# A change to a kernel

A Trainium2 kernel in raw Bass. Each change is traced through the code before it is run; then its result is given, and at the end why.

## The inputs

From the reference program:

~~~python
D_MODEL = 1024
BATCH = 1
SEQ = 512
DEPTH = 1
DSA_HEADS = 8
DSA_HEAD_DIM = 64
DSA_WIDTH = DSA_HEADS * DSA_HEAD_DIM
IDX_HEADS = 8
IDX_DIM = 64
TOPK_MAX = 256
Q_BLOCK = 128
ROPE_THETA = 10000.0
GDN_HEADS = 8
GDN_DK = 64
GDN_DV = 64
GDN_QK_WIDTH = GDN_HEADS * GDN_DK
GDN_V_WIDTH = GDN_HEADS * GDN_DV
CONV_WIDTH = 4
CONV_CH = 2 * GDN_QK_WIDTH + GDN_V_WIDTH
CHUNK = 64
N_GROUPS = 4
EXPERTS_PER_GROUP = 4
N_EXPERTS = N_GROUPS * EXPERTS_PER_GROUP
TOP_K_IN_GROUP = 2
D_EXPERT = 256
NORM_EPS = 1e-6
SPLIT_SIZES = (DSA_WIDTH, DSA_WIDTH, DSA_WIDTH, IDX_HEADS * IDX_DIM, IDX_DIM, IDX_HEADS,
               GDN_QK_WIDTH, GDN_QK_WIDTH, GDN_V_WIDTH, GDN_V_WIDTH, GDN_HEADS, GDN_HEADS,
               D_MODEL, D_MODEL)
D_IN = sum(SPLIT_SIZES)
kernel_name = "hybrid_dsa_gdn_hmoe_block"
_drawn_inputs = setup_inputs
def setup_inputs(seed: int = 0) -> dict:
    key = jax.random.key(seed)
    ks = jax.random.split(key, 26)
    f32 = jnp.float32
    L, D = DEPTH, D_MODEL
    def nrm(k, shape, scale):
        return jax.random.normal(k, shape, f32) * scale
    dt = jax.random.uniform(ks[9], (L, GDN_HEADS), f32, 0.001, 0.1)
    return {
        "x": nrm(ks[0], (BATCH, SEQ, D), 1.0),
        "c": nrm(ks[1], (BATCH, D), 1.0),
        "positions": jnp.tile(jnp.arange(SEQ, dtype=jnp.int32)[None], (BATCH, 1)),
        "w_ada": nrm(ks[2], (L, D, 6 * D), 0.25 * D ** -0.5),
        "b_ada": nrm(ks[3], (L, 6 * D), 0.01),
        "mix_norm_pre": 1.0 + nrm(ks[4], (L, D), 0.02),
        "mix_norm_post": 1.0 + nrm(ks[5], (L, D), 0.02),
        "w_in": nrm(ks[6], (L, D, D_IN), D ** -0.5),
        "conv_w": nrm(ks[7], (L, CONV_WIDTH, CONV_CH), CONV_WIDTH ** -0.5),
        "a_log": jnp.log(jax.random.uniform(ks[8], (L, GDN_HEADS), f32, 1.0, 16.0)),
        "dt_bias": dt + jnp.log(-jnp.expm1(-dt)),
        "gdn_norm": 1.0 + nrm(ks[10], (L, GDN_DV), 0.02),
        "w_branch_dsa": nrm(ks[11], (L, DSA_WIDTH, D), DSA_WIDTH ** -0.5),
        "w_branch_gdn": nrm(ks[12], (L, GDN_V_WIDTH, D), GDN_V_WIDTH ** -0.5),
        "w_out": nrm(ks[13], (L, D, D), D ** -0.5),
        "ffn_norm_pre": 1.0 + nrm(ks[14], (L, D), 0.02),
        "ffn_norm_post": 1.0 + nrm(ks[15], (L, D), 0.02),
        "w_router_group": nrm(ks[16], (L, D, N_GROUPS), D ** -0.5),
        "b_router_group": nrm(ks[17], (L, N_GROUPS), 0.01),
        "w_router_expert": nrm(ks[18], (L, D, N_EXPERTS), D ** -0.5),
        "b_router_expert": nrm(ks[19], (L, N_EXPERTS), 0.01),
        "w_expert_gate": nrm(ks[20], (L, N_EXPERTS, D, D_EXPERT), D ** -0.5),
        "w_expert_up": nrm(ks[21], (L, N_EXPERTS, D, D_EXPERT), D ** -0.5),
        "w_expert_down": nrm(ks[22], (L, N_EXPERTS, D_EXPERT, D), D_EXPERT ** -0.5),
    }
def setup_inputs(seed=0):
    import zlib
    import numpy as np
    out = dict(_drawn_inputs(seed))
    spreads = {}
    factors = {'mix_norm_pre': 3.607,
     'mix_norm_post': 6.695,
     'gdn_norm': 6.878,
     'ffn_norm_post': 8.0,
     'b_router_group': 6.336,
     'b_router_expert': 7.885}
    for name, (base, spread) in spreads.items():
        noise = np.random.default_rng([zlib.crc32(name.encode()), seed]).standard_normal(out[name].shape)
        drawn = base * np.exp(spread * noise) if base else spread * noise
        out[name] = __import__('jax').numpy.asarray(drawn.astype(out[name].dtype))
    for name, factor in factors.items():
        out[name] = (out[name] * factor).astype(out[name].dtype)
    return out
~~~

## The kernel

This version passes the check below. Parts that the changes do not touch are left out, as marked.

~~~python
from contextlib import ExitStack
import numpy as np
import concourse.bass as bass
from concourse import mybir
from concourse.alu_op_type import AluOpType as ALU
F32 = mybir.dt.float32
I32 = mybir.dt.int32
ACT = mybir.ActivationFunctionType
AX = mybir.AxisListType
P = 128
D, T = 1024, 512
KD, TB = D // P, T // P
H, DH = 8, 64
HW = H * DH
NKEEP = 128
NEG = -1e30
FAR = -3e38
# ... lines 18 to 23 stand in the diff
C_IW = C_IK + DH
C_GQ = C_IW + H
C_Z = C_GQ + 3 * HW
C_B = C_Z + HW
C_GA = C_B + 2 * H
C_GB = C_GA + D
# ... lines 30 to 36 stand in the diff
    i = np.arange(P)
    sq = np.zeros((P, N_SQ, P), np.float32)
    sq[:, M_ID] = np.eye(P)
    sq[:, M_UPPER] = i[:, None] <= i[None, :]
# ... lines 41 to 48 left out
    col = np.zeros((P, N_COL), np.float32)
    half = DH // 2
    freq = np.float32(10000.0) ** (-np.arange(0, DH, 2, dtype=np.float32) / np.float32(DH))
    col[:, K_FREQ] = freq[i % half]
    col[:, K_SIGN] = np.where(i % DH < half, -1, 1)
    col[:, K_HALFPI] = np.pi / 2
# ... lines 55 to 60 stand in the diff
def plan_products():
    plan = [(("rows",), "v")]
    for n in range(4):
# ... lines 64 to 66 left out
    for n, it in enumerate(seq):
# ... lines 68 to 102 left out
    for n in range(len(todo) + 2):
# ... lines 104 to 107 left out
        if n >= 2:
            plan.append((("pv",) + todo[n - 2], "v"))
    plan += [(("ot", k, f), "av"[k]) for k in range(2) for f in range(4)]
    for f in range(KD):
# ... lines 112 to 118 stand in the diff
    PLAN = plan_products()
    ORDER = {name: n for n, (name, _) in enumerate(PLAN)}
    TURN, seen = {}, {"v": 0, "a": 0}
# ... lines 122 to 124 left out
    with ExitStack() as ctx:
        def sb(name, shape, dt=F32):
            return ctx.enter_context(nc.sbuf_tensor(name, shape, dt))
        def sem(name):
            return ctx.enter_context(nc.semaphore(name))
        sq = sb("sq", [P, N_SQ, P])
        col = sb("col", [P, N_COL])
        rows = sb("rows", [N_ROWS, P])
        cols = sb("cols", [P, N_ROWS])
        mod = sb("mod", [P, 32])
        modrow = sb("modrow", [1, 2, 512])
        acol = sb("acol", [P, 2, KD])
# ... lines 137 to 143 stand in the diff
        XN = sb("XN", [P, TB, D])
        HT = sb("HT", [P, KD, T])
        QKI = sb("QKI", [P, 12, T])
        KI = sb("KI", [P, T])
        V = sb("V", [P, TB, HW])
        C = sb("C", [P, 12, T])
        SZ = sb("SZ", [P, TB, HW])
        W = sb("W", [P, 3, KD, 512])
        AR = sb("AR", [P, 2, KD, 256])
        g1p = sb("g1p", [P, D])
        g2p = sb("g2p", [P, D])
        IS = sb("IS", [P, 1152])
        IW = sb("IW", [P, 1152])
        sc = sb("sc", [P, 16, 32])
        st = sb("st", [P, 40])
        S = sb("S", [P, 4, DH])
        small = sb("small", [P, TB, 24])
        ps = [ctx.enter_context(nc.psum_tensor(f"ps{n}", [P, 512], F32)) for n in range(BANKS)]
        ident = sq[:, M_ID, :]
        QT, KT, IQ = QKI[:, 0:4, :], QKI[:, 4:8, :], QKI[:, 8:12, :]
# ... lines 164 to 167 left out
        Xf = X[:, :, :].rearrange("p a n -> p (a n)")
        ARf = AR[:, :, :, :].rearrange("p a k n -> p (a k n)")
        raw = IS[:, 0:1024].rearrange("p (a n) -> p a n", n=512)
        acc = V
        consts_in, rows_in, x_in, pos_in, bias_in, small_sem = (sem(n) for n in (
            "consts_in", "rows_in", "x_in", "pos_in", "bias_in", "small_sem"))
        post1_in, post2_in = sem("post1_in"), sem("post2_in")
        weights_in = [sem(f"weights_in{n}") for n in range(3)]
        ada_in = [sem(f"ada_in{n}") for n in range(2)]
# ... lines 177 to 189 stand in the diff
        def product_ready(eng, name):
            eng.wait_ge(product_done, ORDER[name] + 1)
        def took(name, ins):
            who, turn = TURN[name]
            ins.then_inc(vector_took if who == "v" else scalar_took, 1)
# ... lines 195 to 201 left out
        WREADY = {}
# ... lines 203 to 209 left out
        def weights_ready(eng, name):
            slot, v = WREADY[name]
            eng.wait_ge(weights_in[slot], v)
# ... lines 213 to 225 stand in the diff
            def ada(n):
                for k in (2 * n, 2 * n + 1):
                    if k >= 2:
                        sp.wait_ge(ada_used, k - 1)
                    sp.dma_start(AR[:, k % 2], w_ada.rearrange("(k p) n -> p k n", p=P)[:, :, 256 * k:256 * k + 256])\
                      .then_inc(ada_in[k % 2], 16)
            def weights(name):
                i = WAT[name]
                if i >= 3:
                    sp.wait_ge(weights_used, i - 2)
                dst, done = wslot(name), weights_in[i % 3]
# ... lines 237 to 264 left out
            ada(11)
            for name in WBLOCKS[WAT["ga0"]:]:
                weights(name)
# ... lines 268 to 335 stand in the diff
            def link(ins):
                done[0] += 1
                ins.then_inc(pool_step, 1)
# ... lines 339 to 346 stand in the diff
                if n >= 2:
                    pool.wait_ge(s["rope_set"], n - 1)
                pool.tensor_tensor(ropeT[:, n % 2, :], raw[:, n % 2, :], cosT, ALU.mult).then_inc(s["cos_part"], 1)
            for c in range(TB):
# ... lines 351 to 359 left out
                    pool.tensor_tensor(heads(A["KBG"]), of_group(KTOK[:, c, :], g),
                                       scal("nbgc", c, g).unsqueeze(2).to_broadcast([P, 4, DH]), ALU.mult)\
                        .then_inc(s["g_operands"], 1)
                    pool.tensor_tensor(heads(A["VB"]), of_group(VTOK[:, c, :], g),
                                       scal("beta", c, g).unsqueeze(2).to_broadcast([P, 4, DH]), ALU.mult)\
# ... lines 365 to 368 left out
                    pool.tensor_tensor(heads(A["KDEC"]), of_group(KTOK[:, c, :], g),
                                       heads(A["E1"])[:, :, P - 1:P].to_broadcast([P, 4, DH]), ALU.mult)\
                        .then_inc(s["kd_set"], 1)
                    pool.wait_ge(s["kd_set"], u + 1)
                    pool.tensor_tensor(heads(A["E1"]), heads(A["E1"]),
                                       sq[:, M_UPPER, :].unsqueeze(1).to_broadcast([P, 4, P]), ALU.mult)\
                        .then_inc(s["decay_masked"], 1)
                    link(pool.tensor_tensor(heads(A["E2"]), heads(A["E2"]),
                                            sq[:, M_LOWER, :].unsqueeze(1).to_broadcast([P, 4, P]), ALU.mult))
                    pool.tensor_tensor(heads(A["E2"]), heads(A["E2"]),
                                       scal("beta", c, g).unsqueeze(2).to_broadcast([P, 4, P]), ALU.mult)\
                        .then_inc(s["decay_masked"], 1)
                for g in range(2):
                    A = G[g]
                    pool.wait_ge(s["l_set"], 2 * c + g + 1)
                    link(pool.tensor_tensor(heads(A["LM"]), heads(A["E2"]),
                                            sq[:, M_LEVEL, :].unsqueeze(1).to_broadcast([P, 4, P]), ALU.mult))
                    pool.tensor_tensor(heads(A["XL"]), ident.unsqueeze(1).to_broadcast([P, 4, P]), heads(A["LM"]),
                                       ALU.subtract).then_inc(s["x0_set"], 1)
                for lv in range(1, LEVELS):
                    for g in range(2):
# ... lines 390 to 392 left out
                        else:
                            pool.wait_ge(product_done, ORDER[("Y", c, lv - 1, g)] + 1)
# ... lines 395 to 400 stand in the diff
            def link(ins):
                done[0] += 1
                ins.then_inc(scalar_step, 1)
                act.wait_ge(scalar_step, done[0])
# ... lines 405 to 409 left out
            act.dma_start(sq[:, :, :], sq_c.rearrange("p (a n) -> p a n", n=P)).then_inc(consts_in, 16)
            act.dma_start(col[:, :], col_c).then_inc(consts_in, 16)
            act.dma_start(HT[:, 0, :].bitcast(I32), bc(positions, T)).then_inc(pos_in, 16)
# ... lines 413 to 608 left out
            for t in range(TB):
                act.activation(SZ[:, 2:4, :].rearrange("p a n -> p (a n)"), X[:, t, :], ACT.Square,
                               accum_out=ssq[:, t:t + 1]).then_inc(s["mse_done"], 1)
                act.wait_ge(s["mse_done"], t + 1)
            act.activation(rstd, ssq, ACT.Sqrt, bias=col[:, K_EPS:K_EPS + 1], scale=1.0 / D).then_inc(s["mse_root"], 1)
            act.wait_ge(s["xn2_done"], 1)
            for t in range(TB):
                act.activation(XN[:, t, :], X[:, t, :], ACT.Copy, scale=rstd[:, t:t + 1]).then_inc(s["xn_done"], 1)
            for f in range(1, KD, 2):
                name = ("h2", f)
                product_ready(act, name)
                took(name, act.activation(HT[:, f, :], bank(name), ACT.Identity, scale=acol[:, 1, f:f + 1],
                                          bias=mod[:, 16 + f:17 + f]))
            act.wait_ge(s["route_exp"], 1)
# ... lines 623 to 638 stand in the diff
        @block.vector
        def _(dve):
            done = [0]
            def link(ins):
                done[0] += 1
                ins.then_inc(vector_step, 1)
                dve.wait_ge(vector_step, done[0])
            def own(name):
                dve.wait_ge(vector_took, TURN[name][1])
# ... lines 648 to 681 left out
                dve.sem_inc(s["ada_summed"], 1)
# ... lines 683 to 760 left out
            link(dve.tensor_tensor(t3("t3"), small[:, :, 16:24], small_in[:, 92:100].unsqueeze(1).to_broadcast([P, TB, H]),
                                   ALU.add))
            dve.scalar_tensor_tensor(GSC["t0"], GSC["t3"], -1.0, GSC["t3"], ALU.mult, ALU.max).then_inc(s["gate_e"], 1)
            dve.wait_ge(s["gate_exp"], 3)
            link(dve.tensor_scalar(GSC["beta"], GSC["beta"], 1.0, None, ALU.add))
            dve.reciprocal(GSC["beta"], GSC["beta"]).then_inc(s["beg_set"], 1)
            dve.wait_ge(s["gate_ln"], 1)
            link(dve.scalar_tensor_tensor(GSC["t3"], GSC["t3"], 0.0, GSC["t2"], ALU.max, ALU.add))
# ... lines 769 to 771 left out
            took(("gc",), dve.tensor_copy(GSC["gc"], bank(("gc",))[:, 0:32]))
# ... lines 773 to 776 left out
            dve.scalar_tensor_tensor(GSC["nbgc"], GSC["beta"], -1.0, GSC["egc"], ALU.mult, ALU.mult)\
               .then_inc(s["beg_set"], 1)
            link(dve.tensor_scalar(t3("wsc"), small[:, :, 0:8], (H * DH) ** -0.5, None, ALU.mult))
# ... lines 780 to 813 left out
                    dve.tensor_copy(heads(A["LM"]), scal("g", c_, g).unsqueeze(2).to_broadcast([P, 4, P]))\
                       .then_inc(s["diff_set"], 1)
                    product_ready(dve, name)
                    link(dve.tensor_tensor(heads(A["D"]), heads(bank(name)),
                                           scal("gc", c_, g).unsqueeze(2).to_broadcast([P, 4, P]), ALU.subtract))
                    dve.tensor_scalar(A["XU"], A["D"], 0.0, None, ALU.min).then_inc(s["clip_set"], 1)
                    dve.tensor_scalar(A["XL"], A["D"], 0.0, None, ALU.max).then_inc(s["clip_set"], 1)
                    dve.wait_ge(scalar_took, TURN[name][1])
                    rw = slice(64 * g, 64 * g + 64)
                    dve.tensor_tensor(heads(A["QG"])[rw], C[rw, 0:4, c_ * P:(c_ + 1) * P], heads(A["EG"])[rw], ALU.mult)\
# ... lines 824 to 843 left out
                        took(name, dve.tensor_copy(A["D"], bank(name)))
# ... lines 845 to 847 left out
                        took(name, dve.tensor_tensor(A["XL"], A["XL"], bank(name), ALU.subtract))
# ... lines 849 to 851 left out
                    took(name, dve.tensor_copy(A["VN"], bank(name)[:, 0:256]))
# ... lines 853 to 859 left out
                        link(dve.tensor_tensor(S[rw], S[rw], heads(A["EG"])[rw, :, P - 1:P].to_broadcast([64, 4, DH]),
                                               ALU.mult))
# ... lines 862 to 900 left out
            dve.tensor_reduce(GSC["osum"], V[:, :, :].rearrange("p t (h n) -> p (t h) n", n=DH), AX.X, ALU.add)\
# ... lines 902 to 904 left out
            link(dve.tensor_tensor(o4, o4, GSC["orr"].unsqueeze(2).to_broadcast([P, 32, DH]), ALU.mult))
# ... lines 906 to 937 left out
                dve.tensor_tensor(X[:, t, :], X[:, t, :], YS[:, t, :], ALU.add).then_inc(s["x1_done"], 1)
# ... lines 939 to 946 left out
            R = IS[:, 128:1024].rearrange("p (a t n) -> p a t n", t=TB, n=16)
            def b4(ap):
                return ap.unsqueeze(2).to_broadcast([P, TB, 4])
# ... lines 950 to 952 left out
            took(("router",), dve.tensor_tensor(RL, bank(("router",))[:, 0:128].rearrange(
                "p (t n) -> p t n", n=32)[:, :, 0:20], small_in[:, 0:20].unsqueeze(1).to_broadcast([P, TB, 20]), ALU.add))
# ... lines 955 to 964 left out
            dve.tensor_tensor(GSC["t1"][:, 0:16].rearrange("p (t n) -> p t n", n=4), gl, b4(sv(0)), ALU.subtract)\
# ... lines 966 to 975 left out
            dve.tensor_tensor(GSC["t0"][:, 0:4], sv(4), sv(2), ALU.subtract).then_inc(s["route_exp"], 1)
            dve.wait_ge(s["gate_exp"], 5)
            gs = GSC["t2"][:, 0:16].rearrange("p (t n) -> p t n", n=4)
            link(dve.tensor_reduce(sv(6), gs, AX.X, ALU.add))
            link(dve.tensor_scalar(sv(7), GSC["t3"][:, 0:4], 1.0, None, ALU.add))
# ... lines 981 to 1019 stand in the diff
            def begin(name):
                n = at[0]
                assert PLAN[n][0] == name, (PLAN[n], name)
                if n >= BANKS:
                    who, turn = TURN[PLAN[n - BANKS][0]]
                    pe.wait_ge(vector_took if who == "v" else scalar_took, turn)
                return ps[n % BANKS]
            def end(ins):
                ins.then_inc(product_done, 1)
                at[0] += 1
            def mm(o, a, b, first=True, last=True):
                return pe.matmul(o, a, b, start=first, stop=last)
            def taken(name):
                who, turn = TURN[name]
                pe.wait_ge(vector_took if who == "v" else scalar_took, turn)
            def four_transposes(name, src):
                b = begin(name)
                for k in range(4):
                    ins = pe.transpose(b[:, k * P:(k + 1) * P], src(k), ident)
                end(ins)
            def ada(n, k):
# ... lines 1041 to 1047 stand in the diff
                for j in range(4):
                    ins = mm(b[:, j:j + 1], modrow[0:1, k % 2, j * P:(j + 1) * P], ones[0:1, 0:1])
                end(ins)
# ... lines 1051 to 1060 left out
            def used():
                pe.wait_ge(product_done, at[0])
                pe.sem_inc(weights_used, 1)
            pe.wait_ge(rows_in, 64)
            pe.wait_ge(consts_in, 32)
# ... lines 1066 to 1072 stand in the diff
                adac(n, n)
            pe.wait_ge(s["xn_done"], TB)
            for f in range(KD):
# ... lines 1076 to 1083 left out
            for n, it in enumerate(seq):
                kind, m = it
# ... lines 1086 to 1272 left out
            pe.wait_ge(s["xn_done"], 2 * TB)
# ... lines 1274 to 1277 left out
            b = begin(("router",))
            for t in range(TB):
                for k in range(KD):
# ... lines 1281 to 1308 stand in the diff
def kernel(**inputs):
    import numpy as _np
# ... lines 1311 to 1317 stand in the diff
        arrays[f"in_{name}"] = a
        args.append(nc.dram_tensor(f"in_{name}", a.shape, _mybir.dt.from_np(a.dtype), kind="ExternalInput").ap())
    for name, a in zip(("squares", "columns"), constants()):
        arrays[name] = a
        args.append(nc.dram_tensor(name, a.shape, _mybir.dt.float32, kind="ExternalInput").ap())
# ... lines 1323 to 1326 left out
~~~

## The check

Each version is built for the chip and then run in the instruction-level simulator with its race detector on. The run must end, and the outputs must be finite and agree with the reference within bounds. A version can fail by a data race, a semaphore race, a deadlock, NaN or inf, wrong values, a read of memory that it has not written, or a refusal by the build. The simulator fills memory that was never written with NaN and refuses most reads of bytes that still belong to an earlier tile.

## Change 1, to the kernel above

~~~diff
--- before.py
+++ after.py
@@ -18,6 +18,7 @@
 EPS = 1e-6
 NE, DE, NG, EG = 16, 256, 4, 4
 BANKS = 8
+TILES = 2 * T // P + NE - 1
 LEVELS = 7
 C_Q, C_K, C_V, C_IQ = 0, HW, 2 * HW, 3 * HW
 C_IK = 4 * HW
@@ -30,7 +31,9 @@
 (M_ID, M_UPPER, M_HEADS, M_CAUSAL, M_LOWER, M_SWAP, M_LEVEL) = range(7)
 N_SQ = M_LEVEL + LEVELS
 (K_FREQ, K_SIGN, K_HALFPI, K_EPS, K_ONE, K_TIE) = range(6)
-N_COL = K_TIE + 4
+K_TOKEN = K_TIE + 4
+K_ROW = K_TOKEN + TB
+N_COL = K_ROW + 32
 (R_C, R_PRE1, R_PRE2, R_CONV) = (0, KD, 2 * KD, 3 * KD)
 N_ROWS = R_CONV + 4 * 12
 def constants():
@@ -55,6 +58,8 @@
     col[:, K_EPS] = EPS
     col[:, K_ONE] = 1
     col[:, K_TIE:K_TIE + 4] = [4, 3, 2, 1]
+    col[:, K_TOKEN:K_TOKEN + TB] = i[:, None] + P * np.arange(TB)
+    col[:, K_ROW:] = np.arange(32)
     return sq.reshape(P, N_SQ * P), col
 def rotated():
     return [("q", m) for m in range(4)] + [("k", m) for m in range(4)] + [("iq", m) for m in range(4)] + [("ik", 0)]
@@ -112,7 +117,7 @@
         plan += [(("ga", f), "a"), (("ya", f), "v"), (("gb", f), "a"), (("yb", f), "v")]
     plan += [(("y", t, u), "v") for t in range(TB) for u in range(2)]
     plan += [(("h2", f), "va"[f % 2]) for f in range(KD)]
-    plan.append((("router",), "v"))
+    plan += [(("router",), "v"), (("rank",), "v")]
     return plan
 def layer_kernel(nc, x, cond, positions, w_ada, b_ada, mix_pre, mix_post, w_in, conv_w, a_log, dt_bias, gdn_norm,
                  w_bd, w_bg, w_out, ffn_pre, ffn_post, w_rg, b_rg, w_re, b_re, w_eg, w_eu, w_ed, sq_c, col_c, out):
@@ -137,7 +142,6 @@
         ccol = sb("ccol", [P, KD])
         bada = sb("bada", [12, 512])
         ones = sb("ones", [P, P])
-        bsel = sb("bsel", [12, 12, P])
         wroute = sb("wroute", [P, KD, 20])
         small_in = sb("small_in", [P, 20 + 64 + 16])
         X = sb("X", [P, TB, D])
@@ -177,13 +181,13 @@
         product_done, vector_took, scalar_took = sem("product_done"), sem("vector_took"), sem("scalar_took")
         vector_step, scalar_step, pool_step = sem("vector_step"), sem("scalar_step"), sem("pool_step")
         weights_used, ada_used = sem("weights_used"), sem("ada_used")
-        names = ("ones_set bsel_set ccol_done ada_summed modrow_set mod_set stats1 rms1 rstd1 xn_done acol_done h_set "
+        names = ("ones_set  ccol_done ada_summed modrow_set mod_set stats1 rms1 rstd1 xn_done acol_done h_set "
                  "angle_set trig_set raw_set cos_part rope_set v_set small_set conv_raw conv_sum conv_set "
                  "z_set square_set root_set normed tok_set gate_exp gate_e gate_ln gbeta_set gcum_set egc_set beg_set relu_set relu_used scores_set "
                  "diff_set clip_set decay_set eg_set decay_masked qg_set aq_set l_set lm_set x0_set inv_set invt_set y_set "
                  "kd_set nw_set vn_set state_set state_fix o_set g_operands neg_set prob_set pt_set dsa_set gdn_sq gdn_sum gdn_root gdn_r gdn_set "
                  "ot_set sig_set merged_set x_again y_copied y_stat y_root y_set xn2_done h2_set "
-                 "route_exp route_set out_done post_norm mse_done mse_root x1_done").split()
+                 "route_exp route_set out_done post_norm mse_done mse_root x1_done y_sum").split()
         s = {n: sem(n) for n in dict.fromkeys(names)}
         def bank(name):
             return ps[ORDER[name] % BANKS][:, :]
@@ -213,13 +217,84 @@
         Wf = W[:, :, :, :].rearrange("p a k n -> p (a k n)")
         HALF = 3 * KD * 512 // 2
         def expert_gu(slot):
-            return Wf[:, slot * HALF:slot * HALF + KD * 512].rearrange("p (u k f) -> p u k f", u=2, k=KD)
+            return Wf[:, slot * HALF:slot * HALF + KD * 512].rearrange("p (k u f) -> p k u f", u=2, k=KD)
         def expert_d(slot):
             return Wf[:, slot * HALF + KD * 512:(slot + 1) * HALF].rearrange("p (k n) -> p k n", k=2)
+        tile_stored = [sem(f"tile_stored{n}") for n in range(2)]
         expert_in = [sem(f"expert_in{n}") for n in range(2)]
-        expert_used = [sem(f"expert_used{n}") for n in range(2)]
-        gu_done, silu_done, act_done, down_done, sum_done = (sem(n) for n in (
-            "gu_done", "silu_done", "act_done", "down_done", "sum_done"))
+        rows_gathered = [sem(f"rows_gathered{n}") for n in range(2)]
+        (turned, h_scalar, h_vector, gu_done, silu_done, act_done, act_turned, act_back, down_done, out_scalar,
+         out_vector, table_zero, zeros_set, rows_stored, address_set, scattered, order_in, experts_set,
+         both_in) = (sem(n) for n in (
+            "turned h_scalar h_vector gu_done silu_done act_done act_turned act_back down_done out_scalar "
+            "out_vector table_zero zeros_set rows_stored address_set scattered order_in experts_set "
+            "both_in").split())
+        xs_d = nc.dram_tensor("xs_rows", (T, D), F32, kind="Internal").ap()
+        place_d = nc.dram_tensor("place_token", (P * TILES, 1), I32, kind="Internal").ap()
+        yd = nc.dram_tensor("place_rows", (P * TILES, D), F32, kind="Internal").ap()
+        def wait_from(eng, what, value):
+            if not isinstance(value, int) or value > 0:
+                eng.wait_ge(what, value)
+        def steps(eng, step):
+            for j in range(3):
+                step(j, j % 2)
+            pairs = (TILES - 5) // 2
+            with eng.Fori(0, pairs) as i:
+                for k in range(2):
+                    step(i * 2 + (3 + k), (3 + k) % 2)
+            for j in range(3 + 2 * pairs, TILES):
+                step(j, j % 2)
+        Y1 = QKI[:, 0:8, :].rearrange("p (t u) n -> p t (u n)", u=2)
+        Y2 = Wf[:, 0:TB * D].rearrange("p (t n) -> p t n", n=D)
+        GX = V[:, :, :].rearrange("p (s u) n -> p s (u n)", s=2)
+        HX = [C[:, 2 * n:2 * n + 2, :].rearrange("p a (k n) -> p (a k) n", n=P) for n in range(2)]
+        YT = [C[:, 4 + 2 * n:6 + 2 * n, :].rearrange("p a n -> p (a n)") for n in range(2)]
+        SI = [C[:, 8, 256 * n:256 * n + 256] for n in range(2)]
+        AC = [C[:, 9, 256 * n:256 * n + 256] for n in range(2)]
+        ACT_T = [C[:, 10, 256 * n:256 * n + 256] for n in range(2)]
+        eid = sb("eid", [P, 32], I32)
+        address = sb("address", [P, 2 * TB], I32)
+        token = sb("token", [P, TB], I32)
+        order = sb("order", [P, TILES], I32)
+        C_raw = IS[:, 0:2 * 515 + 2]
+        def conv_raw(m):
+            return IS[:, (m % 2) * 516:(m % 2) * 516 + 515]
+        ada_acc = V
+        ada_sum = IW[:, 0:1024].rearrange("p (a n) -> p a n", n=512)
+        cos_out = AR
+        def gspace(g):
+            base = Xf[:, g * 2048:(g + 1) * 2048]
+            b2 = ARf[:, g * 2048:(g + 1) * 2048]
+            b3 = C[:, 8 + 2 * g:10 + 2 * g, :].rearrange("p a n -> p (a n)")
+            return {
+                "E1": base[:, 0:512], "E2": base[:, 512:1024], "XU": base[:, 1024:1536], "XL": base[:, 1536:2048],
+                "D": b2[:, 0:512], "LM": b2[:, 512:1024], "EG": b2[:, 1024:1536],
+                "QG": ARf[:, 1536:2048], "NW": ARf[:, 3584:4096],
+                "KBG": b3[:, 0:256], "VB": b3[:, 256:512], "KDEC": b3[:, 512:768], "VN": b3[:, 768:1024],
+            }
+        G = [gspace(g) for g in range(2)]
+        def heads(ap, n=4):
+            return ap.rearrange("p (h n) -> p h n", h=n)
+        def of_group(ap, g):
+            return ap.rearrange("p (m k n) -> p m k n", k=2, n=DH)[:, :, g, :]
+        def scal(name, c, g):
+            return GSC[name][:, 8 * c + g:8 * c + 8:2]
+        OG = IQ
+        OD = C[:, 0:4, :]
+        OAT, OGT = C[:, 4:8, :], C[:, 8:12, :]
+        MT = QKI[:, 0:8, :]
+        YS = XN
+        SM = [Xf[:, n * 512:(n + 1) * 512] for n in range(3)]
+        PR = [Xf[:, (3 + n) * 512:(4 + n) * 512] for n in range(2)]
+        PT = [Xf[:, (5 + n) * 512:(6 + n) * 512] for n in range(2)]
+        AOFF = {1: 0, 2: 256, 3: 640}
+        def scores(t, b):
+            return t[:, AOFF[b]:AOFF[b] + P * (b + 1)]
+        TODO = [(b, h) for b in range(TB) for h in range(H)]
+        GSC = {n: sc[:, i, :] for i, n in enumerate(
+            "beta g gc egc bgc nbgc t0 t1 t2 t3 osum orr wsc".split())}
+        ssq, rstd = st[:, 0:4], st[:, 4:8]
+        negm, rsum, rinv, rmax = st[:, 8:12], st[:, 12:16], st[:, 16:20], st[:, 20:24]
         block = ctx.enter_context(nc.Block())
         @block.sync
         def _(sp):
@@ -268,68 +343,25 @@
                 if name == "ga1":
                     sp.wait_ge(s["dsa_set"], TB * H)
                     sp.dma_start(X[:, :, :], x.rearrange("(t p) d -> p t d", p=P)).then_inc(s["x_again"], 16)
+            sp.wait_ge(s["xn_done"], 2 * TB)
+            sp.dma_start(xs_d.rearrange("(t p) d -> p t d", p=P), XN[:, :, :]).then_inc(rows_stored, 16)
             sp.wait_ge(weights_used, NW_BLOCKS)
-            def expert(e, slot):
+            sp.wait_ge(experts_set, 1)
+            def expert(j, slot):
+                wait_from(sp, down_done, j - 1)
+                at = slice(j, j + 1) if isinstance(j, int) else bass.ds(j, 1)
+                e = sp.value_load(eid[0:1, at], min_val=0, max_val=NE - 1)
                 gu, dn = expert_gu(slot), expert_d(slot)
-                sp.dma_start(gu[:, 0], w_eg[e].rearrange("(k p) f -> p k f", p=P)).then_inc(expert_in[slot], 16)
-                sp.dma_start(gu[:, 1], w_eu[e].rearrange("(k p) f -> p k f", p=P)).then_inc(expert_in[slot], 16)
-                sp.dma_start(dn, w_ed[e].rearrange("(k p) n -> p k n", p=P)).then_inc(expert_in[slot], 16)
-            for slot in range(2):
-                expert(slot, slot)
-            eg2, eu2, ed2 = (w.rearrange("(i s) a b -> i s a b", s=2) for w in (w_eg, w_eu, w_ed))
-            with sp.Fori(1, NE // 2) as i:
-                for slot in range(2):
-                    sp.wait_ge(expert_used[slot], i)
-                    gu, dn = expert_gu(slot), expert_d(slot)
-                    for u, w in enumerate((eg2, eu2)):
-                        sp.dma_start(gu[:, u], w[bass.ds(i, 1), slot].rearrange("i (k p) f -> p (i k) f", p=P))\
-                          .then_inc(expert_in[slot], 16)
-                    sp.dma_start(dn, ed2[bass.ds(i, 1), slot].rearrange("i (k p) n -> p (i k) n", p=P))\
+                for u, w in enumerate((w_eg, w_eu)):
+                    sp.dma_start(gu[:, :, u, :], w[bass.ds(e, 1)].rearrange("i (k p) f -> p (i k) f", p=P))\
                       .then_inc(expert_in[slot], 16)
+                sp.dma_start(dn, w_ed[bass.ds(e, 1)].rearrange("i (k p) n -> p (i k) n", p=P))\
+                  .then_inc(expert_in[slot], 16)
+            steps(sp, expert)
             for t in range(TB):
                 sp.wait_ge(s["post_norm"], t + 1)
                 sp.dma_start(out[t * P:(t + 1) * P, :], XN[:, t, :]).then_inc(s["out_done"], 16)
             sp.wait_ge(s["out_done"], 16 * TB)
-        yacc = QKI[:, 0:8, :].rearrange("p (t u) n -> p t (u n)", u=2)
-        C_raw = IS[:, 0:2 * 515 + 2]
-        def conv_raw(m):
-            return IS[:, (m % 2) * 516:(m % 2) * 516 + 515]
-        ada_acc = V
-        ada_sum = IW[:, 0:1024].rearrange("p (a n) -> p a n", n=512)
-        cos_out = AR
-        def gspace(g):
-            base = Xf[:, g * 2048:(g + 1) * 2048]
-            b2 = ARf[:, g * 2048:(g + 1) * 2048]
-            b3 = C[:, 8 + 2 * g:10 + 2 * g, :].rearrange("p a n -> p (a n)")
-            return {
-                "E1": base[:, 0:512], "E2": base[:, 512:1024], "XU": base[:, 1024:1536], "XL": base[:, 1536:2048],
-                "D": b2[:, 0:512], "LM": b2[:, 512:1024], "EG": b2[:, 1024:1536],
-                "QG": ARf[:, 1536:2048], "NW": ARf[:, 3584:4096],
-                "KBG": b3[:, 0:256], "VB": b3[:, 256:512], "KDEC": b3[:, 512:768], "VN": b3[:, 768:1024],
-            }
-        G = [gspace(g) for g in range(2)]
-        def heads(ap, n=4):
-            return ap.rearrange("p (h n) -> p h n", h=n)
-        def of_group(ap, g):
-            return ap.rearrange("p (m k n) -> p m k n", k=2, n=DH)[:, :, g, :]
-        def scal(name, c, g):
-            return GSC[name][:, 8 * c + g:8 * c + 8:2]
-        OG = IQ
-        OD = C[:, 0:4, :]
-        OAT, OGT = C[:, 4:8, :], C[:, 8:12, :]
-        MT = QKI[:, 0:8, :]
-        YS = XN
-        SM = [Xf[:, n * 512:(n + 1) * 512] for n in range(3)]
-        PR = [Xf[:, (3 + n) * 512:(4 + n) * 512] for n in range(2)]
-        PT = [Xf[:, (5 + n) * 512:(6 + n) * 512] for n in range(2)]
-        AOFF = {1: 0, 2: 256, 3: 640}
-        def scores(t, b):
-            return t[:, AOFF[b]:AOFF[b] + P * (b + 1)]
-        TODO = [(b, h) for b in range(TB) for h in range(H)]
-        GSC = {n: sc[:, i, :] for i, n in enumerate(
-            "beta g gc egc bgc nbgc t0 t1 t2 t3 osum orr wsc".split())}
-        ssq, rstd = st[:, 0:4], st[:, 4:8]
-        negm, rsum, rinv, rmax = st[:, 8:12], st[:, 12:16], st[:, 16:20], st[:, 20:24]
         @block.gpsimd
         def _(pool):
             done = [0]
@@ -339,8 +371,6 @@
                 pool.wait_ge(pool_step, done[0])
             pool.memset(ones[:, :], 1.0).then_inc(s["ones_set"], 1)
             pool.wait_ge(consts_in, 32)
-            pool.tensor_copy(bsel[:, :, :], sq[0:12, M_ID, 0:12].unsqueeze(2).to_broadcast([12, 12, P]))\
-                .then_inc(s["bsel_set"], 1)
             pool.wait_ge(s["trig_set"], 2)
             for n in range(13):
                 pool.wait_ge(s["raw_set"], n + 1)
@@ -395,6 +425,36 @@
                         pool.tensor_tensor(heads(A["LM"]), heads(A["E2"]),
                                            sq[:, M_LEVEL + lv, :].unsqueeze(1).to_broadcast([P, 4, P]), ALU.mult)\
                             .then_inc(s["lm_set"], 1)
+            pool.memset(order[:, :], 0).then_inc(zeros_set, 1)
+            pool.wait_ge(zeros_set, 1)
+            pool.dma_start(place_d.rearrange("(p j) o -> p (j o)", p=P), order[:, :]).then_inc(table_zero, 16)
+            pool.wait_ge(table_zero, 16)
+            pool.wait_ge(address_set, 2)
+            for k in range(2 * TB):
+                pool.indirect_dma_start(place_d, bass.IndirectOffsetOnAxis(address[:, k:k + 1], 0),
+                                        token[:, k % TB:k % TB + 1], None).then_inc(scattered, 16)
+            pool.wait_ge(scattered, 16 * 2 * TB)
+            pool.dma_start(order[:, :], place_d.rearrange("(p j) o -> p (j o)", p=P)).then_inc(order_in, 16)
+            pool.wait_ge(order_in, 16)
+            pool.wait_ge(rows_stored, 16)
+            for j in range(TILES + 2):
+                if j < TILES:
+                    wait_from(pool, turned, j - 1)
+                    pool.indirect_dma_start(GX[:, j % 2, :], None, xs_d,
+                                            bass.IndirectOffsetOnAxis(order[:, j:j + 1], 0))\
+                        .then_inc(rows_gathered[j % 2], 16)
+                if j >= 2:
+                    k = j - 2
+                    pool.wait_ge(out_scalar, k + 1)
+                    pool.wait_ge(out_vector, k + 1)
+                    pool.dma_start(yd.rearrange("(p j) d -> j p d", j=TILES)[k], YT[k % 2]).then_inc(tile_stored[k % 2], 16)
+            pool.wait_ge(tile_stored[0], 16 * ((TILES + 1) // 2))
+            pool.wait_ge(tile_stored[1], 16 * (TILES // 2))
+            for t in range(TB):
+                for k, dst in enumerate((Y1, Y2)):
+                    n = k * TB + t
+                    pool.indirect_dma_start(dst[:, t, :], None, yd,
+                                            bass.IndirectOffsetOnAxis(address[:, n:n + 1], 0)).then_inc(both_in, 16)
         @block.scalar
         def _(act):
             done = [0]
@@ -623,16 +683,38 @@
             act.activation(GSC["t2"], GSC["t1"], ACT.Exp).then_inc(s["gate_exp"], 1)
             act.wait_ge(s["route_exp"], 2)
             act.activation(GSC["t3"][:, 0:4], GSC["t0"][:, 0:4], ACT.Exp).then_inc(s["gate_exp"], 1)
-            with act.Fori(0, NE // 2) as i:
-                for slot in range(2):
-                    for f in range(2):
-                        act.wait_ge(gu_done, i * 8 + (4 * slot + 2 * f + 1))
-                        act.wait_ge(act_done, i * 4 + (2 * slot + f + 1))
-                        ins = act.activation(SZ[:, f, :], ps[2 * f][:, :], ACT.Silu)
-                        ins.then_inc(silu_done, 1)
-            act.wait_ge(sum_done, 8 * NE + 4)
-            for t in range(TB):
-                act.activation(SZ[:, 2:4, :].rearrange("p a n -> p (a n)"), yacc[:, t, :], ACT.Square,
+            def evacuate_h(j, slot):
+                act.wait_ge(turned, j + 1)
+                wait_from(act, gu_done, j - 1)
+                for k in range(4):
+                    ins = act.activation(HX[slot][:, k, :], ps[0][:, k * P:(k + 1) * P], ACT.Identity,
+                                         scale=acol[:, 1, k:k + 1], bias=mod[:, 16 + k:17 + k])
+                ins.then_inc(h_scalar, 1)
+            def act_back_step(j, slot):
+                act.wait_ge(act_turned, j + 1)
+                wait_from(act, down_done, j - 1)
+                act.activation(ACT_T[slot], ps[4][:, 0:256], ACT.Copy).then_inc(act_back, 1)
+            def evacuate_out(j, slot):
+                act.wait_ge(down_done, j + 1)
+                wait_from(act, tile_stored[slot], 16 * (j // 2) if isinstance(j, int) else (j - slot) * 8)
+                act.activation(YT[slot][:, 0:512], ps[5][:, :], ACT.Copy).then_inc(out_scalar, 1)
+            def step(j, slot):
+                act.wait_ge(gu_done, j + 1)
+                wait_from(act, act_done, j - 1)
+                act.activation(SI[slot], ps[2 + slot][:, 0:256], ACT.Silu).then_inc(silu_done, 1)
+                if not isinstance(j, int) or j >= 1:
+                    act_back_step(j - 1, 1 - slot)
+                if not isinstance(j, int) or j < TILES - 1:
+                    evacuate_h(j + 1, 1 - slot)
+                if not isinstance(j, int) or j >= 1:
+                    evacuate_out(j - 1, 1 - slot)
+            evacuate_h(0, 0)
+            steps(act, step)
+            act_back_step(TILES - 1, (TILES - 1) % 2)
+            evacuate_out(TILES - 1, (TILES - 1) % 2)
+            for t in range(TB):
+                act.wait_ge(s["y_sum"], t + 1)
+                act.activation(SZ[:, 2:4, :].rearrange("p a n -> p (a n)"), Y1[:, t, :], ACT.Square,
                                accum_out=ssq[:, t:t + 1]).then_inc(s["mse_done"], 1)
                 act.wait_ge(s["mse_done"], TB + t + 1)
             act.activation(rstd, ssq, ACT.Sqrt, bias=col[:, K_EPS:K_EPS + 1], scale=1.0 / D).then_inc(s["mse_root"], 1)
@@ -981,39 +1063,83 @@
             link(dve.tensor_tensor(sv(8), sv(6), sv(7), ALU.mult))
             link(dve.reciprocal(sv(8), sv(8)))
             link(dve.tensor_tensor(sv(9), sv(8), GSC["t3"][:, 0:4], ALU.mult))
-            link(dve.tensor_tensor(h1, h1, b4(sv(8)), ALU.mult))
-            link(dve.tensor_tensor(h2, h2, b4(sv(9)), ALU.mult))
-            link(dve.tensor_tensor(h1, h1, h2, ALU.add))
-            dg = IW[:, 64:128].rearrange("p (g e t) -> p t g e", g=4, e=4)
-            link(dve.tensor_tensor(dg, ghot.unsqueeze(3).to_broadcast([P, TB, 4, 4]),
-                                   h1.unsqueeze(2).to_broadcast([P, TB, 4, 4]), ALU.mult))
-            link(dve.memset(yacc[:, :, :], 0.0))
-            dgates = IW[:, 64:128].rearrange("p (i n) -> p i n", n=8)
-            gate_now = st[:, 32:40]
-            dve.sem_inc(act_done, 2)
-            dve.sem_inc(sum_done, 4)
-            with dve.Fori(0, NE // 2) as i:
-                dve.tensor_copy(gate_now.unsqueeze(1), dgates[:, bass.ds(i, 1), :]).then_inc(s["route_set"], 1)
-                dve.wait_ge(s["route_set"], i + 1)
-                for slot in range(2):
-                    for f in range(2):
-                        dve.wait_ge(gu_done, i * 8 + (4 * slot + 2 * f + 2))
-                        dve.wait_ge(silu_done, i * 4 + (2 * slot + f + 1))
-                        dve.tensor_tensor(C[:, 2 * slot + f, :], SZ[:, f, :], ps[2 * f + 1][:, :], ALU.mult)\
-                           .then_inc(act_done, 1)
-                    for t in range(TB):
-                        for u in range(2):
-                            n = 2 * t + u
-                            dve.wait_ge(down_done, i * 16 + (8 * slot + n + 1))
-                            y = yacc[:, t, 512 * u:512 * u + 512]
-                            dve.scalar_tensor_tensor(y, ps[4 + n % 4][:, :], gate_now[:, 4 * slot + t:4 * slot + t + 1],
-                                                     y, ALU.mult, ALU.add).then_inc(sum_done, 1)
-                dve.wait_ge(sum_done, i * 16 + 20)
+            o1, o2, both, pos = (IW[:, 64 * n:64 * n + 64].rearrange("p (t n) -> p t n", n=NE) for n in (1, 2, 3, 4))
+            for dst, hot in ((o1, h1), (o2, h2)):
+                link(dve.tensor_tensor(dst.rearrange("p t (g e) -> p t g e", e=4),
+                                       ghot.unsqueeze(3).to_broadcast([P, TB, 4, 4]),
+                                       hot.unsqueeze(2).to_broadcast([P, TB, 4, 4]), ALU.mult))
+            dve.tensor_tensor(both, o1, o2, ALU.add).then_inc(s["route_set"], 1)
+            product_ready(dve, ("rank",))
+            rk = bank(("rank",))
+            incl = rk[:, 0:64].rearrange("p (t n) -> p t n", n=NE)
+            count = IW[:, 320:336]
+            sums = [IW[:, 336:352], IW[:, 352:368]]
+            tiles = IW[:, 368:384]
+            link(dve.tensor_copy(count, rk[:, 64:80]))
+            link(dve.tensor_scalar(tiles, count, 0.0, None, ALU.is_gt))
+            for k in range(1, T // P):
+                link(dve.scalar_tensor_tensor(tiles, count, float(P * k), tiles, ALU.is_gt, ALU.add))
+            link(dve.tensor_copy(sums[0], tiles))
+            for k in range(4):
+                a, b, w = sums[k % 2], sums[1 - k % 2], 1 << k
+                link(dve.tensor_copy(b[:, 0:w], a[:, 0:w]))
+                link(dve.tensor_tensor(b[:, w:NE], a[:, w:NE], a[:, 0:NE - w], ALU.add))
+            ends = sums[0]
+            cmp = IS[:, 0:512].rearrange("p (j n) -> p j n", n=NE)
+            rowj = col[:, K_ROW:K_ROW + 32]
+            link(dve.tensor_tensor(cmp, ends.unsqueeze(1).to_broadcast([P, 32, NE]),
+                                   rowj.unsqueeze(2).to_broadcast([P, 32, NE]), ALU.is_le))
+            e_of = IW[:, 384:416]
+            link(dve.tensor_reduce(e_of, cmp, AX.X, ALU.add))
+            dve.tensor_scalar(eid[:, :], e_of, float(NE - 1), None, ALU.min).then_inc(experts_set, 1)
+            link(dve.tensor_tensor(tiles, ends, tiles, ALU.subtract))
+            link(dve.tensor_scalar(pos, incl, float(P), -float(P * TILES - 1), ALU.is_gt, ALU.mult))
+            over = IW[:, 448:512].rearrange("p (t n) -> p t n", n=NE)
+            for k in range(2, T // P):
+                link(dve.tensor_scalar(over, incl, float(P * k), -float(P * TILES - 1), ALU.is_gt, ALU.mult))
+                link(dve.tensor_tensor(pos, pos, over, ALU.add))
+            link(dve.scalar_tensor_tensor(pos, incl, float(TILES), pos, ALU.mult, ALU.add))
+            took(("rank",), dve.scalar_tensor_tensor(pos, pos, -float(TILES),
+                                                     tiles.unsqueeze(1).to_broadcast([P, TB, NE]), ALU.add, ALU.add))
+            own(("rank",))
+            fad = IW[:, 512:520]
+            for n, o in enumerate((o1, o2)):
+                link(dve.tensor_tensor(over, o, pos, ALU.mult))
+                link(dve.tensor_reduce(fad[:, TB * n:TB * n + TB], over, AX.X, ALU.add))
+            dve.tensor_copy(token[:, :], col[:, K_TOKEN:K_TOKEN + TB]).then_inc(address_set, 1)
+            dve.tensor_copy(address[:, :], fad).then_inc(address_set, 1)
+            def evacuate_h(j, slot):
+                dve.wait_ge(turned, j + 1)
+                wait_from(dve, gu_done, j - 1)
+                for k in range(4, KD):
+                    ins = dve.tensor_scalar(HX[slot][:, k, :], ps[1][:, (k - 4) * P:(k - 3) * P], acol[:, 1, k:k + 1],
+                                            mod[:, 16 + k:17 + k], ALU.mult, ALU.add)
+                ins.then_inc(h_vector, 1)
+            def evacuate_out(j, slot):
+                dve.wait_ge(down_done, j + 1)
+                wait_from(dve, tile_stored[slot], 16 * (j // 2) if isinstance(j, int) else (j - slot) * 8)
+                dve.tensor_copy(YT[slot][:, 512:1024], ps[6][:, :]).then_inc(out_vector, 1)
+            def step(j, slot):
+                dve.wait_ge(silu_done, j + 1)
+                wait_from(dve, act_turned, j - 1)
+                dve.tensor_tensor(AC[slot], SI[slot], ps[2 + slot][:, 256:512], ALU.mult).then_inc(act_done, 1)
+                if not isinstance(j, int) or j < TILES - 1:
+                    evacuate_h(j + 1, 1 - slot)
+                if not isinstance(j, int) or j >= 1:
+                    evacuate_out(j - 1, 1 - slot)
+            evacuate_h(0, 0)
+            steps(dve, step)
+            evacuate_out(TILES - 1, (TILES - 1) % 2)
+            dve.wait_ge(both_in, 16 * 2 * TB)
+            for t in range(TB):
+                link(dve.tensor_scalar(Y1[:, t, :], Y1[:, t, :], sv(8)[:, t:t + 1], None, ALU.mult))
+                dve.scalar_tensor_tensor(Y1[:, t, :], Y2[:, t, :], sv(9)[:, t:t + 1], Y1[:, t, :], ALU.mult, ALU.add)\
+                   .then_inc(s["y_sum"], 1)
             dve.wait_ge(s["mse_root"], 2)
             link(dve.reciprocal(rstd, rstd))
             for t in range(TB):
-                link(dve.scalar_tensor_tensor(yacc[:, t, :], yacc[:, t, :], rstd[:, t:t + 1], g2p[:, :], ALU.mult, ALU.mult))
-                dve.tensor_tensor(XN[:, t, :], X[:, t, :], yacc[:, t, :], ALU.add).then_inc(s["post_norm"], 1)
+                link(dve.scalar_tensor_tensor(Y1[:, t, :], Y1[:, t, :], rstd[:, t:t + 1], g2p[:, :], ALU.mult, ALU.mult))
+                dve.tensor_tensor(XN[:, t, :], X[:, t, :], Y1[:, t, :], ALU.add).then_inc(s["post_norm"], 1)
         @block.tensor
         def _(pe):
             at = [0]
@@ -1041,7 +1167,7 @@
                 b = begin(("ada", n))
                 pe.wait_ge(s["ada_summed"], n + 1)
                 mm(b[:, :], ones[:, :], ada_sum[:, n % 2, :], True, False)
-                end(mm(b[:, :], bsel[:, n, :], bada[:, :], False, True))
+                end(mm(b[:, :], sq[0:12, M_ID, n:n + 1].to_broadcast([12, P]), bada[:, :], False, True))
             def adac(n, k):
                 b = begin(("adac", n))
                 taken(("ada", n))
@@ -1066,7 +1192,6 @@
             b = begin(("rows",))
             end(pe.transpose(b[:, 0:N_ROWS], rows[:, :], sq[0:N_ROWS, M_ID, 0:N_ROWS]))
             pe.wait_ge(s["ones_set"], 1)
-            pe.wait_ge(s["bsel_set"], 1)
             pe.wait_ge(bias_in, 16)
             for n in range(4):
                 ada(n, n)
@@ -1281,28 +1406,63 @@
                     ins = mm(b[:, 32 * t:32 * t + 20], HT[:, k, t * P:(t + 1) * P], wroute[:, k, :], k == 0, k == KD - 1)
             end(ins)
             taken(("router",))
-            with pe.Fori(0, NE // 2) as i:
-                for slot in range(2):
-                    pe.wait_ge(expert_in[slot], i * 48 + 48)
-                    gu, dn = expert_gu(slot), expert_d(slot)
-                    for f in range(2):
-                        for u in range(2):
-                            pe.wait_ge(act_done, i * 4 + (2 * slot + f + 1))
-                            for k in range(KD):
-                                ins = mm(ps[2 * f + u][:, :], gu[:, u, k, f * P:(f + 1) * P], HT[:, k, :],
-                                         k == 0, k == KD - 1)
-                            ins.then_inc(gu_done, 1)
-                    pe.wait_ge(act_done, i * 4 + (2 * slot + 4))
-                    for t in range(TB):
-                        for u in range(2):
-                            n = 2 * t + u
-                            pe.wait_ge(sum_done, i * 16 + (8 * slot + n + 1))
-                            for k in range(2):
-                                ins = mm(ps[4 + n % 4][:, :], C[:, 2 * slot + k, t * P:(t + 1) * P],
-                                         dn[:, k, 512 * u:512 * u + 512], k == 0, k == 1)
-                            ins.then_inc(down_done, 1)
-                    pe.wait_ge(down_done, i * 16 + (8 * slot + 8))
-                    pe.sem_inc(expert_used[slot], 1)
+            b = begin(("rank",))
+            pe.wait_ge(s["route_set"], 1)
+            both = IW[:, 192:256].rearrange("p (t n) -> p t n", n=NE)
+            for t in range(TB):
+                for k in range(t + 1):
+                    mm(b[:, NE * t:NE * t + NE], sq[:, M_UPPER, :] if k == t else ones[:, :], both[:, k, :],
+                       k == 0, k == t)
+            for k in range(TB):
+                ins = mm(b[:, 64:80], ones[:, :], both[:, k, :], k == 0, k == TB - 1)
+            end(ins)
+            taken(("rank",))
+            def turn_rows(j, slot):
+                n = j // 2 if isinstance(j, int) else None
+                pe.wait_ge(rows_gathered[slot], 16 * (j // 2 + 1) if n is not None else (j - slot) * 8 + 16)
+                wait_from(pe, h_scalar, j)
+                wait_from(pe, h_vector, j)
+                for k in range(KD):
+                    ins = pe.transpose(ps[k // 4][:, (k % 4) * P:(k % 4 + 1) * P], GX[:, slot, k * P:(k + 1) * P], ident)
+                ins.then_inc(turned, 1)
+            def gate_up(j, slot):
+                pe.wait_ge(expert_in[slot], 48 * (j // 2 + 1) if isinstance(j, int) else (j - slot) * 24 + 48)
+                pe.wait_ge(h_scalar, j + 1)
+                pe.wait_ge(h_vector, j + 1)
+                wait_from(pe, act_done, j - 1)
+                gu = expert_gu(slot)
+                for k in range(KD):
+                    ins = mm(ps[2 + slot][:, :], HX[slot][:, k, :], gu[:, k].rearrange("p u f -> p (u f)"),
+                             k == 0, k == KD - 1)
+                ins.then_inc(gu_done, 1)
+            def turn_act(j, slot):
+                pe.wait_ge(act_done, j + 1)
+                wait_from(pe, act_back, j)
+                for k in range(2):
+                    ins = pe.transpose(ps[4][:, k * P:(k + 1) * P], AC[slot][:, k * P:(k + 1) * P], ident)
+                ins.then_inc(act_turned, 1)
+            def down(j, slot):
+                pe.wait_ge(act_back, j + 1)
+                wait_from(pe, out_scalar, j)
+                wait_from(pe, out_vector, j)
+                dn = expert_d(slot)
+                for u in range(2):
+                    for k in range(2):
+                        ins = mm(ps[5 + u][:, :], ACT_T[slot][:, k * P:(k + 1) * P], dn[:, k, 512 * u:512 * u + 512],
+                                 k == 0, k == 1)
+                ins.then_inc(down_done, 1)
+            def step(j, slot):
+                gate_up(j, slot)
+                if not isinstance(j, int) or j >= 1:
+                    turn_act(j - 1, 1 - slot)
+                if not isinstance(j, int) or j < TILES - 1:
+                    turn_rows(j + 1, 1 - slot)
+                if not isinstance(j, int) or j >= 1:
+                    down(j - 1, 1 - slot)
+            turn_rows(0, 0)
+            steps(pe, step)
+            turn_act(TILES - 1, (TILES - 1) % 2)
+            down(TILES - 1, (TILES - 1) % 2)
 _INS = ['x', 'c', 'positions', 'w_ada', 'b_ada', 'mix_norm_pre', 'mix_norm_post', 'w_in', 'conv_w', 'a_log', 'dt_bias',
         'gdn_norm', 'w_branch_dsa', 'w_branch_gdn', 'w_out', 'ffn_norm_pre', 'ffn_norm_post', 'w_router_group',
         'b_router_group', 'w_router_expert', 'b_router_expert', 'w_expert_gate', 'w_expert_up', 'w_expert_down']
@@ -1311,7 +1471,7 @@
     import concourse.bacc as _bacc
     from concourse import mybir as _mybir
     from concourse.bass_utils import run_bass_kernel_spmd as _run
-    nc = _bacc.Bacc("TRN2", target_bir_lowering=False, num_devices=1, dynamic_dma_scratch_size=1024)
+    nc = _bacc.Bacc("TRN2", target_bir_lowering=False, num_devices=1, dynamic_dma_scratch_size=4096)
     arrays, args = {}, []
     for name in _INS:
         a = _np.ascontiguousarray(_np.asarray(inputs[name])[0])
~~~

### Trace

1. Hunks in order.
- Constants: `TILES` = 8 + 15 = 23; `K_TOKEN` (4 columns) and `K_ROW` (32) join `col`.
- Plan: `("rank",)` after `("router",)`.
- Buffers: `bsel` and its semaphore leave; `eid`, `address`, `token`, `order` come; DRAM gets `xs_d`, `place_d`, `yd`; views of V, C, QKI and W get new roles.
- SP: stores XN, then loads weights by tile, the expert number read from `eid`.
- Pool: builds a place table, gathers token rows, stores tile outputs, gathers both outputs per token.
- ACT, DVE, PE: the dense expert loop becomes a pipeline over 23 tiles on banks 0 to 6.
- `ada`: bias selector from the identity. DMA scratch: 1024 to 4096.

2. Space. `bsel` frees 12·128·4 = 6144 bytes per partition. Added are 128 + 32 + 16 + 92 for the integer tiles, 144 for `col` and 3072 scratch. Use shrinks.

3. Bias selector. `sq[0:12, M_ID, n:n+1].to_broadcast([12, P])` gives lhsT[k, m] = 1 only for k = n, so each output row receives `bada[n]`, as intended. Its data comes with `pe.wait_ge(consts_in, 32)`, which precedes it. The dropped `bsel_set` wait has no remaining consumer.

4. Rank product. DVE increments `route_set` on `both` = `IW[:, 192:256]`; PE waits for 1 and reads the same columns. `M_UPPER` is i <= j, hence an inclusive rank, with `ones` adding earlier blocks; columns 64:80 get totals. Groups share a bank, but each closes before the next starts. The Trainium skill says a first matmul clears bits, not data, so finished columns survive. Bank release: the last PSUM read, `scalar_tensor_tensor(pos, incl, ...)`, is linked before `took(("rank",), ...)`. PE then waits `taken(("rank",))` before reusing banks.

5. Is the address arithmetic right? For r = incl - 1, tile = start + r//128 and row = r%128, so address = (r%128)·23 + start + r//128 = 23r - 2943·(r//128) + start. The code forms 23·incl, minus 2943 for each of incl > 128, 256, 384, minus 23, plus `tiles`, which by then is `ends - tiles` = start. Sample r = 130: 131·23 - 2943 - 23 = 47 + start; directly 2·23 + 1 + start. Equal. The prefix sum runs w = 1, 2, 4, 8 and ends in `sums[0]`. Tile total is at most floor((1024 + 16·127)/128) = 23. `e_of` counts `ends <= j`; unused tiles give 16, clipped to 15. All values are exact in fp32.

6. Does scratch overlap live data? `IW` pieces are 64:320 for four maps, 320:336, 336:368, 368:384, 384:416, 448:512 and 512:520: disjoint. `cmp` takes `IS[:, 0:512]`, overlapping `R` at 128 and up. `h1`, `h2`, `ghot` are last read by linked operations before that. `sv(8)` and `sv(9)` are needed at the end, and their definition is in left-out lines. The old code put `dg` at IW 64, which leaves 0:64 unclaimed, but the placement is not printed and stays open.

7. Place table. `order` memset → `zeros_set` → DMA into `place_d` → `table_zero`. Then `address_set` >= 2, which both DVE copies must have incremented. Eight scatters write distinct places, since each (token, choice) has its own rank; `scattered` is awaited at the full 128. Reloading `order` follows that. Unfilled places hold token 0, so gathers stay in bounds and finite. `xs_d` is ordered by `rows_stored`. Whether a checker would regard the eight scatters as overlapping by their whole table is not shown; their actual bytes are disjoint.

8. Loop indices. `steps` does 0, 1, 2; then 9 trips covering 3 to 20; then 21, 22. Symbolic j = 3, slot 1: `(j - slot) * 8 + 16` = 32 = 16·(3//2 + 1); `(j - slot) * 24 + 48` = 96 = 48·2. For `evacuate_out(j - 1, 1 - slot)` at j = 4: (3 - 1)·8 = 16 = 16·(3//2). At j = 20: (19 - 1)·8 = 144 = 16·9. All agree.

9. Buffer reuse at distance two. GX: gather j waits `turned` >= j-1, thus tile j-2 turned. HX: `gu_done` >= j-1. SI: `act_done` >= j-1. AC: `act_turned` >= j-1. ACT_T: `down_done` >= j-1. YT: `tile_stored[slot]` counts j//2 stores. Weights: `down_done` >= j-1 before reload. Every count names tile j-2. Evacuations increment on the last of four; the Trainium skill gives ACT and DVE strict FIFO queues.

10. Banks. 0 and 1: `turn_rows(j)` waits `h_scalar`, `h_vector` >= j. 2+slot: `act_done` >= j-1, and DVE reads only after `silu_done`, so ACT and DVE are not in that bank together. 4: `act_back` >= j. 5 and 6: `out_scalar`, `out_vector` >= j, one reader each. No collision remains.

11. Can the pipeline stall? PE step j: gate_up(j), turn_act(j-1), turn_rows(j+1), down(j-1). turn_rows(j+1) needs Pool trip j+1, hence the store of tile j-2 issued in trip j. That needs out counts j-1, made by ACT and DVE in their step j-1 after `down(j-2)` of PE step j-1. `evacuate_h(j)` there needs gather j, which trip j issues before its store. First trips: j = 0 and 1 gather without stores. Last: trips 23 and 24 store 21 and 22, the latter after the tails `turn_act(22)`, `act_back_step(22)`, `down(22)`. No cycle appears. SP is only held by `down_done` and `experts_set`.

12. Matrix layout. gu is k, u, f, giving gate in 0:256 and up in 256:512; Silu reads the first, DVE multiplies the second. AC is transposed by 128-column halves and meets `dn[:, k, ...]`. HX applies `acol[:, 1]` and `mod[:, 16 + k]`, as h2 does. Values follow.

13. Final sum. Stores number 12 and 11, matching 16·12 and 16·11. Y2 covers Wf 0:4096, last used by tile 22 in slot 0, whose store Pool has awaited; Y1 covers MT, long consumed. DVE waits `both_in` 128, links the scale, increments `y_sum`; ACT waits it before Square. Later DVE reads of Y1 follow `mse_root` 2, hence `y_sum`. The final XN write follows `rows_stored` through Pool.

14. Builder items. `sp.value_load` with `bass.ds(j, 1)` on `eid`, and the register-indexed weight DMA, are new in form; the latter resembles the removed `bass.ds(i, 1)`. Casting is done on DVE, not in a DMA. GPSIMD touches no PSUM, and indirect DMAs are issued from GPSIMD, as the Trainium skill requires.

15. Weighing. No certain fault was found. Left open are the placement of `sv` and the treatment of scatters. The riskiest new access is the row gather through `order`, closed by `pool.wait_ge(order_in, 16)` with `pool.wait_ge(rows_stored, 16)`. The forecast is a pass.

Verdict before the run: it passes the check (chance of passing: 75 in 100).

### Result

The version passed the check.

## Why change 1 passed

A near version failed with a semaphore race:

~~~text
SemaphoreRace: Activation (I-1749) waits for semaphore $218 tile_stored >= 336, which can be met by Pool (I-738) (incremented it to 336) and also by Pool (I-741) (incremented it to 352): on hardware the wait may pass after either.
~~~

From that version to this one:

~~~diff
--- before.py
+++ after.py
@@ -221,11 +221,12 @@
         def expert_d(slot):
             return Wf[:, slot * HALF + KD * 512:(slot + 1) * HALF].rearrange("p (k n) -> p k n", k=2)
+        tile_stored = [sem(f"tile_stored{n}") for n in range(2)]
         expert_in = [sem(f"expert_in{n}") for n in range(2)]
         rows_gathered = [sem(f"rows_gathered{n}") for n in range(2)]
         (turned, h_scalar, h_vector, gu_done, silu_done, act_done, act_turned, act_back, down_done, out_scalar,
-         out_vector, tile_stored, table_zero, zeros_set, rows_stored, address_set, scattered, order_in, experts_set,
+         out_vector, table_zero, zeros_set, rows_stored, address_set, scattered, order_in, experts_set,
          both_in) = (sem(n) for n in (
             "turned h_scalar h_vector gu_done silu_done act_done act_turned act_back down_done out_scalar "
-            "out_vector tile_stored table_zero zeros_set rows_stored address_set scattered order_in experts_set "
+            "out_vector table_zero zeros_set rows_stored address_set scattered order_in experts_set "
             "both_in").split())
         xs_d = nc.dram_tensor("xs_rows", (T, D), F32, kind="Internal").ap()
@@ -447,6 +448,7 @@
                     pool.wait_ge(out_scalar, k + 1)
                     pool.wait_ge(out_vector, k + 1)
-                    pool.dma_start(yd.rearrange("(p j) d -> j p d", j=TILES)[k], YT[k % 2]).then_inc(tile_stored, 16)
-            pool.wait_ge(tile_stored, 16 * TILES)
+                    pool.dma_start(yd.rearrange("(p j) d -> j p d", j=TILES)[k], YT[k % 2]).then_inc(tile_stored[k % 2], 16)
+            pool.wait_ge(tile_stored[0], 16 * ((TILES + 1) // 2))
+            pool.wait_ge(tile_stored[1], 16 * (TILES // 2))
             for t in range(TB):
                 for k, dst in enumerate((Y1, Y2)):
@@ -695,5 +697,5 @@
             def evacuate_out(j, slot):
                 act.wait_ge(down_done, j + 1)
-                wait_from(act, tile_stored, (j - 1) * 16)
+                wait_from(act, tile_stored[slot], 16 * (j // 2) if isinstance(j, int) else (j - slot) * 8)
                 act.activation(YT[slot][:, 0:512], ps[5][:, :], ACT.Copy).then_inc(out_scalar, 1)
             def step(j, slot):
@@ -1116,5 +1118,5 @@
             def evacuate_out(j, slot):
                 dve.wait_ge(down_done, j + 1)
-                wait_from(dve, tile_stored, (j - 1) * 16)
+                wait_from(dve, tile_stored[slot], 16 * (j // 2) if isinstance(j, int) else (j - slot) * 8)
                 dve.tensor_copy(YT[slot][:, 512:1024], ps[6][:, :]).then_inc(out_vector, 1)
             def step(j, slot):
~~~

The easiest place to break is reuse of the two `YT` buffers. Pool stores tile k with a DMA, and ACT and DVE must see that store landed before writing tile k+2. Stores of tiles 20 and 21 can be in flight together.

The near version counted all stores on one `tile_stored` and waited `(j - 1) * 16`. The message's 336 is (22 - 1)·16, so the waiter I-1749 is `evacuate_out` for tile 22, needing store 20. Likely I-738 is store 20 and I-741 store 21: 21 is issued once both out counts reach 22, and nothing makes it follow that wait or the completion of store 20. Its increments can help fill 336 while store 20 is unfinished.

The message says that the wait may pass after either store. The Trainium skill's DMA page gives the reason and the rule: engines finish independently, so each in-flight slot needs its own semaphore.

Here `.then_inc(tile_stored[k % 2], 16)` separates the slots. Tile 22 waits `16 * (j // 2)` = 176, which is the eleven even stores 0 to 20. The next even store, 22, is issued only after both halves of tile 22 are evacuated, so nothing else can raise that count. The near version's overwrite of `YT` on a chip is not run.

The trace in hindsight. The forecast was right, but the deciding risk was only brushed: steps 8 and 9 checked that the `tile_stored` values name the right store, without asking whether the other slot's store could meet the wait. Step 15 named the `order` gather as riskiest instead.

Step 11 is false in "SP is only held by `down_done` and `experts_set`": SP also waits `xn_done` at 2·TB, `weights_used` and, at the end, `post_norm` and `out_done`. None of these closes a cycle.

These numbers recount correctly: 23 tiles, 47 + start, 144 and 12 with 11 stores.

Step 6 rests on left-out lines for `sv`, `h1`, `h2` and `ghot`. The result settles, for the checker, that placement, the eight scatters of step 7 and the register loads of step 14.

To carry over. When DMAs from alternating buffers may be in flight together, check that each buffer has its own completion semaphore and that its next DMA cannot be issued before the previous one has completed or the wait on it has passed; a correct total on a shared counter that an uncounted DMA can also raise does not show which DMA landed.
